# A change to a kernel

A Trainium2 kernel in raw Bass. Each change is traced through the code before it is run; then its result is given, and at the end why.

## The inputs

From the reference program:

~~~python
D_MODEL = 1024
BATCH = 1
SEQ = 128
DEPTH = 2
DEC_BATCH = 1
DEC_SEQ = 512
PAST_LEN = 128
GRID_W = 64
D_MIX = D_MODEL
SSD_WIDTH = D_MIX // 2
SSD_HEAD_DIM = 64
SSD_HEADS = SSD_WIDTH // SSD_HEAD_DIM
SSD_GROUPS = 2
SSD_STATE = 64
SSD_CONV = 5
SSD_CHUNK = 128
SSD_XBC = SSD_WIDTH + 2 * SSD_GROUPS * SSD_STATE
MLA_WIDTH = D_MIX - SSD_WIDTH
MLA_V_DIM = 64
MLA_HEADS = MLA_WIDTH // MLA_V_DIM
MLA_NOPE_DIM = 64
MLA_ROPE_DIM = 32
MLA_Q_RANK = 384
MLA_KV_RANK = 256
ROPE_THETA = 10000.0
Q_BLOCK = 128
D_FF = 2816
N_EXPERTS = 8
TOP_K = 2
D_FF_EXPERT = 1408
N_DENSE_LAYERS = (DEPTH + 1) // 2
N_MOE_LAYERS = DEPTH // 2
N_MOD = 6
EPS = 1e-6
IN_COLS = SSD_WIDTH + SSD_XBC + 2 * SSD_HEADS + MLA_Q_RANK + MLA_KV_RANK + MLA_ROPE_DIM
kernel_name = "hybrid_ssd_mla_prefix_diffusion_step"
~~~

The reference program's inputs, by name, type and shape:

~~~text
x_prompt: float32 [1, 128, 1024]
x_sample: float32 [1, 512, 1024]
cache_ckv: float32 [1, 2, 128, 256]
cache_krope: float32 [1, 2, 128, 32]
state_ssm: float32 [1, 2, 2, 8, 64, 64]
c: float32 [1, 1024]
c_ctx: float32 [1024]
w_mod: float32 [2, 1024, 6144]
b_mod: float32 [2, 6144]
norm_pre_mix: float32 [2, 1024]
norm_post_mix: float32 [2, 1024]
norm_pre_ffn: float32 [2, 1024]
norm_post_ffn: float32 [2, 1024]
w_in: float32 [2, 1024, 1968]
conv_w: float32 [2, 5, 768]
conv_b: float32 [2, 768]
dt_bias: float32 [2, 2, 8]
a_log: float32 [2, 2, 8]
d_skip: float32 [2, 8]
ssd_norm: float32 [2, 512]
q_norm: float32 [2, 384]
w_uq: float32 [2, 384, 768]
kv_norm: float32 [2, 256]
w_ukv: float32 [2, 256, 1024]
mla_norm: float32 [2, 512]
w_out: float32 [2, 1024, 1024]
ffn_w_gate: float32 [1, 1024, 2816]
ffn_w_up: float32 [1, 1024, 2816]
ffn_w_down: float32 [1, 2816, 1024]
moe_router: float32 [1, 1024, 8]
moe_w_gate: float32 [1, 8, 1024, 1408]
moe_w_up: float32 [1, 8, 1024, 1408]
moe_w_down: float32 [1, 8, 1408, 1024]
~~~

## The kernel

This version passes the check below. Parts that the changes do not touch are left out, as marked.

~~~python
import itertools
import math
from contextlib import ExitStack
import concourse.bass as bass
from concourse import mybir
F32 = mybir.dt.float32
F32R = mybir.dt.float32r
U32 = mybir.dt.uint32
ALU = mybir.AluOpType
ACT = mybir.ActivationFunctionType
AX_X = mybir.AxisListType.X
P = 128
# ... lines 13 to 17 left out
TB = T // P
LB = LAT // P
HT = T // 2
SEQ_OF = [0] * LB + [1]
SSDW, NH, HD, NG, NS = 512, 8, 64, 2, 64
# ... lines 23 to 52 left out
    def up(self, n=1):
        self.sent += n
        return self.sem, n
    def at(self, n):
        return self.sem, self.base + n
# ... lines 58 to 65 left out
        self.nc, self.io, self.ctx = nc, io, ctx
# ... lines 67 to 81 left out
        views, at = {}, 0
# ... lines 83 to 98 left out
    def sig(self, name):
        if name not in self.signals:
            if self.free:
                self.signals[name] = self.free.pop()
            else:
                self.made.append(name)
                again = self.made.count(name) - 1
                self.signals[name] = Signal(self.nc, self.ctx, f"{name}_{again}" if again else name)
        return self.signals[name]
# ... lines 108 to 113 left out
def chained(signal):
    count = [0]
    def link(eng, ins):
        count[0] += 1
        ins.then_inc(*signal.up())
        eng.wait_ge(*signal.at(count[0]))
# ... lines 120 to 205 left out
    nc, io = p.nc, p.io
# ... lines 207 to 265 left out
def stage_pre_norm(p, l, which, hT, split=None, weights=None):
# ... lines 267 to 342 left out
class Norm:
    def __init__(self, p, l, which, h, split, junk, diagonal=None, scaled=None, rooms=None):
        self.p, self.l, self.which, self.split, self.junk, self.rooms = p, l, which, split, junk, rooms
# ... lines 346 to 349 left out
        self.squared, self.root, self.rstd_out, self.spread_out, self.turned, self.near, self.far, self.high, self.low = (
# ... lines 351 to 367 left out
    def spread(self, dve, link, b):
# ... lines 369 to 373 left out
        dve.tensor_scalar(self.diagonal[:, b % 2], p.ident[:], p.rstd[:, b:b + 1], None,
                          ALU.mult).then_inc(*self.spread_out.up())
# ... lines 376 to 379 left out
    def scale(self, act, b):
# ... lines 381 to 384 left out
        act.activation(self.scaled, p.x[:, b], ACT.Copy, scale=p.rstd[:, b:b + 1]).then_inc(*self.spread_out.up())
    def turn(self, pe, b, bank):
        pe.wait_ge(*self.spread_out.at(b + 1 - self.closed))
# ... lines 388 to 461 left out
    nc, io = p.nc, p.io
# ... lines 463 to 530 left out
                                last = pe.matmul(p.psum[:, g % 8, 0:HT], mw[:, k, (j % 2) * P:(j % 2 + 1) * P],
                                                 mh[:, k, half * HT:(half + 1) * HT], start=first, stop=final)
                    last.then_inc(*mm.up())
            @block.vector
            def _(dve):
                link = chained(dve_c)
                dve.wait_ge(*pads.at(1))
                for g, (i, j, half) in enumerate(groups[0:by_vector]):
                    dve.wait_ge(*mm.at(g + 1))
                    if half is None:
                        lo, hi = w.PIECES[i]
                        for c0, c1, tile in homes:
                            a, b = max(lo, c0), min(hi, c1)
                            if a < b:
                                last = dve.tensor_copy(tile[:, j, a - c0:b - c0], p.psum[:, g % 8, a - lo:b - lo])
                        last.then_inc(*ev.up())
                        continue
                    if half == 0:
                        dve.tensor_copy(pad[:, j % 2, 2:2 + HT], p.psum[:, g % 8, 0:HT]).then_inc(*ev.up())
                        continue
                    dve.tensor_copy(pad[:, j % 2, 2 + HT:2 + LAT], p.psum[:, g % 8, 0:LAT - HT])
                    dve.tensor_copy(pad[:, j % 2, 6 + LAT:6 + LAT + CTX],
                                    p.psum[:, g % 8, LAT - HT:HT]).then_inc(*ev.up())
                    dve.wait_ge(*ev.at(g + 1))
                    width = PADW - 4
                    if j >= 2:
                        dve.wait_ge(*silu_done.at(j - 1))
                    link(dve, dve.tensor_scalar(acc[:, j % 2], pad[:, j % 2, 0:width], cw[:, j, 0:1], None, ALU.mult))
                    for k in range(1, TAPS):
                        ins = dve.scalar_tensor_tensor(out=acc[:, j % 2], in0=pad[:, j % 2, k:k + width],
                                                       scalar=cw[:, j, k:k + 1], in1=acc[:, j % 2],
                                                       op0=ALU.mult, op1=ALU.add)
                        if k < TAPS - 1:
                            link(dve, ins)
                    ins.then_inc(*conv_done.up())
    for signal in p.stream_signals:
        signal.close()
    p.close_stage()
TINY = 2.0 ** -60
def stage_ssd(p, l, t):
    nc, io = p.nc, p.io
    small, st_in = p.sig("ssd_small_ahead"), p.sig("ssd_state_ahead")
    dve_c = p.sig("dve_chain")
    neg_ready, e_ready, u_ready, ln_ready, dt_ready, lnd_ready, a_exp = (p.sig(n) for n in (
        "ssd_neg", "ssd_exp", "ssd_u", "ssd_ln", "ssd_dt", "ssd_lnd", "ssd_a_exp"))
    la_ps, la_sb, la_exps, bias_ready = (p.sig(n) for n in ("ssd_la_ps", "ssd_la_sb", "ssd_la_exps", "ssd_bias"))
    st_turned, st_kept, turned, xst_dve, xst_act, btok_out = (p.sig(n) for n in (
        "ssd_st_turned", "ssd_st_kept", "ssd_turned", "ssd_xst_dve", "ssd_xst_act", "ssd_btok_out"))
    cb_ps, cb_kept, wx_ready, cs_ps, scanned = (p.sig(n) for n in (
        "ssd_cb_ps", "ssd_cb_kept", "ssd_wx", "ssd_cs_ps", "ssd_scanned"))
    fin_kept, fin_turned, fin_out, fin_stored = (p.sig(n) for n in (
        "ssd_fin_kept", "ssd_fin_turned", "ssd_fin_out", "ssd_fin_stored"))
    lab_ps, dec_ready, s_ready, inter_ps, inter_used, y_ps, y_used = (p.sig(n) for n in (
        "ssd_lab_ps", "ssd_decay", "ssd_scores", "ssd_inter_ps", "ssd_inter_used", "ssd_y_ps", "ssd_y_used"))
    squares, parts_ready = p.sig("pn_squares"), p.sig("silu_parts_ready")
    ahead_in, lat_mean, lat_root = p.sig("at_ahead_in"), p.sig("at_mean"), p.sig("at_root")
    with ExitStack() as own:
        def sb(name, shape):
            return p.sb(f"ssd_{name}{l}", shape, ctx=own)
        btok = sb("btok", [P, TB, P])
        s5 = [P, TB, 2 * NH]
        v, neg, e, u, ln, dt, lnd = (sb(n, s5) for n in ("v", "neg", "e", "u", "ln", "dt", "lnd"))
        by_way = [P, 2, TB, NH]
        da, el, bias = sb("da", by_way), sb("el", by_way), sb("bias", by_way)
        lct = sb("lct", [P, 3, 2, TB, NH])
        la, cd, te = lct[:, 0], lct[:, 1], lct[:, 2]
        ect = sb("ect", [P, 3, 2, TB, NH])
        el, cde, tee = ect[:, 0], ect[:, 1], ect[:, 2]
        cdg = sb("cdg", [P, 2, TB, NH // 2])
        spare = t["room"]
        wx = spare[:, 0:4 * SSDW].rearrange("p (a b c) -> p a b c", a=2, b=2)
        hs = spare[:, 4 * SSDW:4 * SSDW + LB * 512].rearrange("p (b d c) -> p b d c", b=LB, d=2)
        hfin = sb("hfin", [P, 2, 256])
        junk, junk2 = sb("junk", [P, QR]), sb("junk2", [P, KVR])
        cbs = sb("cbs", [P, NG, TB, P])
        t1, t2, t3 = sb("t1", [P, SSDW]), sb("t2", [P, SSDW]), sb("t3", [P, SSDW])
        seg = t["qkv_room"][:, 0:4 * NH * P].rearrange("p (r d h c) -> p r d h c", r=2, d=2, h=NH)
        xbc, z, xst, y = t["xbc"], t["z"], t["xst"], t["y_ssd"]
        dtb, alog, dsk, stl = t["dt_bias"], t["a_log"], t["d_skip"], t["stl"]
        dtr = t["dtcq"][:, :, 0:2 * NH]
# ... lines 611 to 617 stand in the diff
        def natural(tile):
            return tile[:].rearrange("p b (d h) -> p b d h", d=2)
        def by_block(tile):
            return tile.rearrange("p d b h -> p b d h")
        with nc.Block() as block:
            @block.sync
            def _(sp):
                mod.load(sp)
                sp.dma_start(t["past"], io["cache_ckv"][0, l]).then_inc(*ahead_in.up(16))
                sp.dma_start(t["kvrow"], io["kv_norm"][l].partition_broadcast(P)).then_inc(*ahead_in.up(16))
                sp.dma_start(t["cos"], io["rope_cos"].rearrange("(b p) r -> p b r", p=P)).then_inc(*ahead_in.up(16))
                sp.dma_start(t["sin"], io["rope_sin"].rearrange("(b p) r -> p b r", p=P)).then_inc(*ahead_in.up(16))
                sp.wait_ge(*fin_out.at(1))
                for d in range(2):
                    for g in range(2):
                        sp.dma_start(io["new_ssm"][0, l, d, 4 * g:4 * g + 4].rearrange("(j h) q n -> (h q) j n", h=2),
                                     stl[:, d, :, g * NS:(g + 1) * NS]).then_inc(*fin_stored.up(16))
                sp.wait_ge(*fin_stored.at(64))
            @block.scalar
            def _(act):
                act.wait_ge(*small.at(0))
                act.activation(alog[:], alog[:], ACT.Exp).then_inc(*a_exp.up())
                act.wait_ge(*neg_ready.at(1))
                act.activation(e[:], neg[:], ACT.Exp).then_inc(*e_ready.up())
                act.wait_ge(*u_ready.at(1))
                act.activation(ln[:], u[:], ACT.Ln).then_inc(*ln_ready.up())
                act.wait_ge(*lnd_ready.at(1))
                act.activation(lnd[:], lnd[:], ACT.Ln).then_inc(*lnd_ready.up())
                def keep_turned(i):
                    b = turn_order[i]
                    act.wait_ge(*turned.at(i + 1))
                    act.activation(xst[:, b], p.psum[:, b % 4], ACT.Copy).then_inc(*xst_act.up())
                act.wait_ge(*la_sb.at(1))
                act.activation(ect[:], lct[:], ACT.Exp).then_inc(*la_exps.up())
                for i in (2, 3, 4):
                    keep_turned(i)
                act.activation(btok[:, 0:4], p.psum[:, 5].rearrange("p (b c) -> p b c", b=4), ACT.Copy)
                act.activation(btok[:, 4], p.psum[:, 6, 0:P], ACT.Copy).then_inc(*btok_out.up())
                act.wait_ge(*cb_ps.at(1))
                act.activation(cbs[:, :, 0:LB].rearrange("p g b c -> p g (b c)"), p.psum[:, 0:2], ACT.Copy)
                act.activation(cbs[:, :, LB], p.psum[:, 2:4, 0:P], ACT.Copy).then_inc(*cb_kept.up())
                def decays(b, d):
                    act.wait_ge(*lab_ps.at(2 * b + d + 1))
                    for h in range(NH):
                        last = act.activation(seg[:, b % 2, d, h], p.psum[:, 2 * d + h // 4, (h % 4) * P:(h % 4 + 1) * P],
                                              ACT.Exp, bias=bias[:, d, b, h:h + 1])
                    last.then_inc(*dec_ready.up())
                act.wait_ge(*bias_ready.at(1))
                decays(0, 0)
                act.wait_ge(*cs_ps.at(LB))
                act.activation(hfin[:].rearrange("p d c -> p (d c)"), p.psum[:, 7], ACT.Copy).then_inc(*fin_kept.up())
                decays(0, 1)
                act.wait_ge(*fin_turned.at(1))
                act.activation(stl[:], p.psum[:, 4].rearrange("p (d j c) -> p d j c", d=2, j=2),
                               ACT.Copy).then_inc(*fin_out.up())
                for b in range(TB):
                    if b + 1 < TB:
                        if b >= 1:
                            act.wait_ge(*y_ps.at(b))
                        decays(b + 1, 0)
                        decays(b + 1, 1)
                    if b >= 1:
                        act.wait_ge(*squares.at(2 * b))
                    act.activation(junk[:], t["dtcq"][:, b, 2 * NH:], ACT.Square,
                                   accum_out=t["stat"][:, 0, b:b + 1]).then_inc(*squares.up())
                    act.activation(junk2[:], t["ckr"][:, b, 0:KVR], ACT.Square,
                                   accum_out=t["stat"][:, 1, b:b + 1]).then_inc(*squares.up())
                act.wait_ge(*lat_mean.at(1))
                act.activation(t["rstd"][:], t["stat"][:], ACT.Sqrt).then_inc(*lat_root.up())
            @block.tensor
            def _(pe):
                def turn_state(src):
                    for d in range(2):
                        for j in range(2):
                            last = pe.transpose(p.psum[:, 4, (2 * d + j) * P:(2 * d + j + 1) * P], src(d, j), p.ident[:])
                    return last
                for i, b in enumerate(turn_order):
                    if b == 4:
                        pe.wait_ge(*xst_dve.at(1))
                    for f in range(4):
# ... lines 698 to 780 left out
            def _(dve):
# ... lines 782 to 859 left out
                for b in range(TB):
# ... lines 861 to 872 left out
                    link(dve, dve.tensor_tensor(heads(t3[:]), heads(xst[:, b]), dsk[:].to_broadcast([P, NH, HD]), ALU.mult))
                    if b < LB:
                        dve.wait_ge(*inter_ps.at(b + 1))
                        for d, out in enumerate((t1, t2)):
# ... lines 877 to 880 left out
                        link(dve, dve.tensor_tensor(t1[:], t1[:], t2[:], ALU.add))
                        link(dve, dve.tensor_tensor(t3[:], t3[:], t1[:], ALU.add))
# ... lines 883 to 885 left out
                    link(dve, dve.tensor_tensor(t3[:], t3[:], p.psum[:, 4], ALU.add))
                    dve.tensor_tensor(y[:, b], t3[:], z[:, b], ALU.mult).then_inc(*y_used.up())
# ... lines 888 to 902 left out
    nc, io = p.nc, p.io
# ... lines 904 to 1315 left out
def gate_rows(p, pe, l, which, gr_ps, gr_ev, first_bank=0):
# ... lines 1317 to 1321 left out
def stage_out_proj(p, l, t, h, ahead=None, r=None):
    nc, io = p.nc, p.io
# ... lines 1324 to 1327 left out
    gr_ps, gr_ev, mm, sq2, m2, r2, res = (p.sig(n) for n in (
        "gate_ps", "gate_out", "out_ps", "out_squares", "out_mean", "out_root", "residual"))
    dve_c, padded, spent = p.sig("dve_chain"), p.sig("router_padded"), p.sig("out_spent")
    with ExitStack() as own:
# ... lines 1332 to 1340 left out
        norm = Norm(p, l, 1, h, l % 2 == 0, used_up, scaled=scaled)
# ... lines 1342 to 1350 left out
        with nc.Block() as block:
            @block.sync
            def _(sp):
# ... lines 1354 to 1359 left out
                if r:
# ... lines 1361 to 1363 left out
                    for b in range(TB - 1):
                        sp.wait_ge(*res.at(b + 1))
                        sp.dma_start(r["kept_x"][b * P:(b + 1) * P], p.x[:, b]).then_inc(*p.sig("x_kept").up(16))
# ... lines 1367 to 1371 left out
            def _(act):
# ... lines 1373 to 1407 left out
                for b in range(TB - 1):
# ... lines 1409 to 1412 left out
                    act.wait_ge(*m2.at(b + 1))
# ... lines 1414 to 1460 left out
            def _(dve):
# ... lines 1462 to 1466 left out
                    dve.tensor_tensor(w_lo[:, i], raw(i), w_hi[:, i].bitcast(F32), ALU.subtract).then_inc(*lo_done.up())
                dve.wait_ge(*landed[0].at(0))
                dve.wait_ge(*landed[1].at(0))
                def take_turned(b):
                    dve.wait_ge(*tr.at(b + 1))
                    for k in range(KD):
                        last = dve.tensor_scalar(yf[:, b % 2, k],
                                                 p.psum[:, 2 * (b % 2) + k // 4, (k % 4) * P:(k % 4 + 1) * P],
                                                 gain[:, k:k + 1], None, ALU.mult)
                    last.then_inc(*ev.up())
                    dve.wait_ge(*ev.at(b + 1))
                    if b >= 2:
                        dve.wait_ge(*mm.at(2 * (b - 1)))
                    link(dve, dve.tensor_copy(y_hi[:, b % 2], yf[:, b % 2]))
                    dve.tensor_tensor(y_lo[:, b % 2], yf[:, b % 2], y_hi[:, b % 2].bitcast(F32),
                                      ALU.subtract).then_inc(*y_out.up())
                split_lo(0)
                take_turned(0)
                dve.wait_ge(*sq.at(1))
                dve.tensor_scalar(stat[:, LB], stat[:, LB], 1.0 / SSDW, EPS, ALU.mult, ALU.add).then_inc(*mean.up())
                split_lo(1)
                for i in range(2, 4):
                    dve.wait_ge(*landed[i].at(16))
                    split_lo(i)
                dve.wait_ge(*gr_ev.at(1))
                for b in range(TB - 1):
                    take_turned(b + 1)
                    if b == 0:
                        dve.wait_ge(*root.at(1))
                        dve.reciprocal(rstd[:, LB], rstd[:, LB]).then_inc(*rs.up())
                    else:
                        norm.take_near(dve, b - 1, 2 * (b % 2))
                    take_residual(p, dve, link, b, sums(b), rows, upd, stat2, rstd2, sq2.at(2 * b + 2), m2, r2.at(b + 1), res)
                    if b >= 1 and norm.split:
                        norm.keep_low(dve, b - 1)
                    norm.invert(dve, b)
                norm.take_near(dve, TB - 2, 2 * ((TB - 1) % 2))
                if norm.split:
                    norm.keep_low(dve, TB - 2)
                if ahead:
                    dve.wait_ge(*spent.at(1))
                    dve.wait_ge(ahead.hi_done, 1)
                    ahead.low(dve, 0)
    p.close_stage()
    norm.closed = TB - 1
    b = TB - 1
    def square_last(act):
        act.activation(used_up[:, 0:512], p.psum[:, 4 + 2 * (b % 2) + 1], ACT.Square,
                       accum_out=stat2[:, b, 1:2]).then_inc(*sq2.up())
        act.wait_ge(*m2.at(1))
        act.activation(rstd2[:, b:b + 1], stat2[:, b, 0:1], ACT.Sqrt).then_inc(*r2.up())
    def residual_last(dve, link):
        take_residual(p, dve, link, b, sums(b), rows, upd, stat2, rstd2, sq2.at(1), m2, r2.at(1), res)
    return norm, res, square_last, residual_last
def take_residual(p, dve, link, b, src, rows, upd, stat2, rstd2, squared, m2, rooted, res):
    s = SEQ_OF[b]
    dve.wait_ge(*squared)
    link(dve, dve.tensor_tensor(stat2[:, b, 0:1], stat2[:, b, 0:1], stat2[:, b, 1:2], ALU.add))
    dve.tensor_scalar(stat2[:, b, 0:1], stat2[:, b, 0:1], 1.0 / D, EPS, ALU.mult, ALU.add).then_inc(*m2.up())
    dve.wait_ge(*rooted)
    link(dve, dve.reciprocal(rstd2[:, b:b + 1], rstd2[:, b:b + 1]))
    link(dve, dve.scalar_tensor_tensor(
        out=upd[:, b % 2].rearrange("p (a c) -> p a c", a=2), in0=src, scalar=rstd2[:, b:b + 1],
        in1=rows[:, s].rearrange("p (a c) -> p a c", a=2), op0=ALU.mult, op1=ALU.mult))
    dve.tensor_tensor(p.x[:, b], p.x[:, b], upd[:, b % 2], ALU.add).then_inc(*res.up())
I32 = mybir.dt.int32
SL = P
MAX_BLOCKS = (2 * T - NE) // SL + NE
SLOT_ROWS = (MAX_BLOCKS + 2) * SL
SCATTERS = [(j, b) for j in range(2) for b in range(TB)]
LATE_ROOM = 20
def scatter_rows(pool, r, j, b):
    pool.indirect_dma_start(
        out=r["slots"], out_offset=bass.IndirectOffsetOnAxis(ap=r["slot"][:, j, b:b + 1], axis=0),
        in_=r["ht"][:, b], in_offset=None).then_inc(r["dispatched"], 16)
def router_programs(p, l, hT, r, last):
    nc, io = p.nc, p.io
    r_in, lg_ps, lg_rows, lg_turned, best, e2_done, turned_act, iota_done, pos_ps, ht_ps = (
        p.sig(n) for n in ("router_in", "router_ps", "router_rows", "router_turned", "router_best", "router_exp",
                           "router_ht_act", "router_iota", "router_pos", "router_ht_ps"))
    mask_ready, strict_ready = p.sig("router_mask"), p.sig("router_strict")
    spread, rest_rows, slot_ready = p.sig("router_spread"), p.sig("router_rest_rows"), p.sig("router_slot")
    dve_c, x_kept, rest_ps = p.sig("dve_chain"), p.sig("x_kept"), p.sig("router_rest_ps")
    table_ready, routed, chosen_ps = p.sig("router_table"), p.sig("router_over"), p.sig("ex_x_turned")
    norm, x_done, square_last, residual_last = last
    ht, wr = r["ht"], r["wr"]
    cursor = [r["raw_at"] + 4 * D * LATE_ROOM]
    def sb(name, shape, dt=F32):
        at = cursor[0]
        cursor[0] += -(-4 * math.prod(shape[1:]) // 32) * 32
        return p.placed(f"rt_{name}{l}", shape, dt, at)
    rows = sb("rows", [P, T])
    lg, top = sb("lg", [P, TB, NE]), sb("top", [P, TB, 8])
    idx, idf = sb("idx", [P, TB, 8], U32), sb("idf", [P, TB, 8])
    full = (T + SL - 1) // SL
    iota, iota_b, iota_n = sb("iota", [P, NE]), sb("iota_b", [P, MAX_BLOCKS]), sb("iota_n", [P, full])
    strict, iota_s, one_hot = sb("strict", [P, P]), sb("iota_s", [P, SL]), sb("one_hot", [P, TB, SL])
    diff, e2 = sb("diff", [P, TB]), sb("e2", [P, TB])
    hit = sb("hit", [P, 2, TB, NE])
    mask = sb("mask", [P, TB + 1, NE])
    first_place = sb("first_place", [P, TB])
    place, chosen = sb("place", [P, TB, NE]), sb("chosen", [P, 2, TB, NE])
    slot_f = sb("slot_f", [P, 2, TB])
    over = sb("over", [P, NE, full])
    nb, end = sb("nb", [P, NE]), sb("end", [P, NE])
    start = sb("start", [P, NE])
    before = sb("before", [P, MAX_BLOCKS, NE])
    eb, fresh, after = sb("eb", [P, MAX_BLOCKS]), sb("fresh", [P, MAX_BLOCKS]), sb("after", [P, 1])
# ... lines 1575 to 1591 stand in the diff
                      allow_small_or_imprecise_dtypes=True).then_inc(*iota_done.up())
        pool.tensor_tensor(strict[:], p.tri[:, 0], p.ident[:], ALU.subtract).then_inc(*strict_ready.up())
        pool.wait_ge(r["cleared"], 16 * (MAX_BLOCKS + 1))
        pool.wait_ge(*slot_ready.at(1))
        pool.wait_ge(*turned_act.at(TB))
        for j, b in SCATTERS:
            scatter_rows(pool, r, j, b)
    def on_tensor(pe):
        pe.wait_ge(*r_in.at(0))
        def logits(bank, lo, hi):
            for turn in range(2):
                for g in range(4):
                    last = pe.matmul(p.psum[32 * g:32 * (g + 1), bank, 0:hi - lo], wr[:, 4 * turn + g, :],
                                     hT[:, 4 * turn + g, lo:hi], start=(turn == 0), stop=(turn == 1))
            return last
        def turn_logits(b):
            return pe.transpose(p.psum[:, 2 + b // 4, (b % 4) * P:(b % 4 + 1) * P], rows[:, b * P:(b + 1) * P],
                                p.ident[:])
        def turn_rows(b):
            if b >= 2:
                pe.wait_ge(*turned_act.at(b - 1))
            for k in range(KD):
                last = pe.transpose(p.psum[:, rows_bank(b) + k // 4, (k % 4) * P:(k % 4 + 1) * P],
                                    hT[:, k, b * P:(b + 1) * P], p.ident[:])
            last.then_inc(*ht_ps.up())
        logits(0, 0, 512).then_inc(*lg_ps.up())
        turn_rows(0)
        pe.wait_ge(*lg_rows.at(1))
        for b in range(LB):
            last = turn_logits(b)
        last.then_inc(*lg_turned.up())
        pe.wait_ge(*x_done.at(1))
        turn_rows(1)
        norm.turn(pe, LB, 0)
        pe.wait_ge(*norm.near.at(1))
        pe.wait_ge(*norm.far.at(1))
        logits(1, 512, T).then_inc(*rest_ps.up())
        pe.wait_ge(*rest_rows.at(1))
        turn_logits(LB).then_inc(*lg_turned.up())
        turn_rows(2)
        turn_rows(3)
        pe.wait_ge(*mask_ready.at(1))
        pe.wait_ge(*strict_ready.at(1))
        n = (TB + 1) * NE
        pe.matmul(p.psum[:, 0, 0:n], strict[:], mask[:].rearrange("p b e -> p (b e)"), start=True, stop=False)
        for j in range(TB):
            last = pe.matmul(p.psum[:, 0, (j + 1) * NE:n], p.ones[:], insert_dim(mask[:, j], 1, TB - j),
                             start=False, stop=(j == TB - 1))
        last.then_inc(*pos_ps.up())
        turn_rows(LB)
        pe.wait_ge(*turned_act.at(TB))
        pe.wait_ge(*spread.at(1))
        for half in range(2):
            for k in range(4):
                for b in range(TB):
                    first = (4 * half + k) * P
                    last = pe.matmul(p.psum[:, 6 + half, k * P:(k + 1) * P], ht[:, b, first:first + P],
                                     one_hot[:, b], start=(b == 0), stop=(b == TB - 1))
            last.then_inc(*chosen_ps.up())
        pe.wait_ge(*table_ready.at(1))
    def on_scalar(act):
        def take_rows(b):
            act.wait_ge(*ht_ps.at(b + 1))
            for half in range(2):
                last = act.activation(ht[:, b, half * 512:(half + 1) * 512], p.psum[:, rows_bank(b) + half], ACT.Copy)
# ... lines 1657 to 1665 stand in the diff
            take_rows(b)
        act.wait_ge(*best.at(1))
        act.activation(e2[:], diff[:], ACT.Exp).then_inc(*e2_done.up())
        act.wait_ge(*table_ready.at(1))
    def on_vector(dve, spare_time):
        link = chained(dve_c)
        dve.memset(mask[:, TB], 0.0)
        residual_last(dve, link)
        dve.wait_ge(*lg_ps.at(1))
        dve.tensor_copy(rows[:, 0:512], p.psum[:, 0]).then_inc(*lg_rows.up())
        norm.invert(dve, LB)
        def two_best(b):
            link(dve, dve.max(top[:, b], lg[:, b]))
            link(dve, dve.max_index(idx[:, b], top[:, b], lg[:, b]))
        dve.wait_ge(*lg_turned.at(1))
        link(dve, dve.tensor_reduce(lg[:, 0:4], p.psum[:, 2].rearrange("p (b g c) -> p b c g", b=4, g=4)[:, :, 0:NE],
                                    AX_X, ALU.add))
        two_best(0)
        two_best(1)
        norm.take_near(dve, LB, 0)
        two_best(2)
        two_best(3)
        spare_time()
        dve.wait_ge(*lg_turned.at(2))
        link(dve, dve.tensor_reduce(lg[:, 4], p.psum[:, 3, 0:P].rearrange("p (g c) -> p c g", g=4)[:, 0:NE],
                                    AX_X, ALU.add))
        two_best(LB)
        link(dve, dve.tensor_copy(idf[:], idx[:]))
        dve.tensor_tensor(diff[:], top[:, :, 1], top[:, :, 0], ALU.subtract).then_inc(*best.up())
        dve.wait_ge(*iota_done.at(4))
        for n in range(2):
            link(dve, dve.tensor_tensor(hit[:, n], insert_dim(iota[:], 1, TB),
                                        idf[:, :, n].to_broadcast([P, TB, NE]), ALU.is_equal))
        dve.tensor_tensor(mask[:, 0:TB], hit[:, 0], hit[:, 1], ALU.add).then_inc(*mask_ready.up())
        dve.wait_ge(*pos_ps.at(1))
        counts = p.psum[:, 0, 0:TB * NE].rearrange("p (b e) -> p b e", b=TB)
        link(dve, dve.tensor_copy(first_place[:], counts[:, :, 0]))
        for b in range(TB):
            last = dve.tensor_scalar(one_hot[:, b], iota_s[:], first_place[:, b:b + 1], mask[:, b, 0:1], ALU.is_equal, ALU.mult)
        last.then_inc(*spread.up())
        link(dve, dve.tensor_tensor(over[:], p.psum[:, 0, TB * NE:(TB + 1) * NE].to_broadcast([P, NE, full]),
                                    insert_dim(iota_n[:], 1, NE), ALU.is_gt))
        link(dve, dve.tensor_reduce(nb[:], over[:], AX_X, ALU.add))
        link(dve, dve.tensor_scalar(nb[:, 0:1], nb[:, 0:1], 1.0, None, ALU.max))
        link(dve, dve.tensor_tensor_scan(end[:], p.ones[:, 0:NE], nb[:], 0.0, ALU.mult, ALU.add))
        link(dve, dve.tensor_tensor(start[:], end[:], nb[:], ALU.subtract))
        link(dve, dve.tensor_scalar(start[:], start[:], float(SL), float(SL), ALU.mult, ALU.add))
        link(dve, dve.tensor_tensor(place[:], counts, insert_dim(start[:], 1, TB), ALU.add))
        link(dve, dve.tensor_tensor(chosen[:], hit[:], insert_dim(place[:], 1, 2), ALU.mult))
        link(dve, dve.tensor_reduce(slot_f[:], chosen[:], AX_X, ALU.add))
        dve.tensor_copy(r["slot"][:], slot_f[:]).then_inc(*slot_ready.up())
        link(dve, dve.tensor_tensor(before[:], insert_dim(end[:], 1, MAX_BLOCKS),
                                    iota_b[:].to_broadcast([P, MAX_BLOCKS, NE]), ALU.is_le))
        link(dve, dve.tensor_reduce(eb[:], before[:], AX_X, ALU.add))
        link(dve, dve.tensor_scalar(eb[:], eb[:], float(NE - 1), None, ALU.min))
        dve.memset(fresh[:, 0:1], 0.0)
        dve.tensor_scalar(after[:], end[:, NE - 1:NE], 1.0, None, ALU.subtract)
        link(dve, dve.tensor_tensor(fresh[:, 1:], eb[:, 1:], eb[:, 0:MAX_BLOCKS - 1], ALU.not_equal))
        dve.tensor_copy(r["table"][:, 0:MAX_BLOCKS], eb[0:1, :])
        dve.tensor_copy(r["table"][:, MAX_BLOCKS:2 * MAX_BLOCKS], fresh[0:1])
        dve.tensor_copy(r["table"][:, 2 * MAX_BLOCKS:2 * MAX_BLOCKS + 1], end[0:1, NE - 1:NE])
        dve.tensor_copy(r["table"][:, 2 * MAX_BLOCKS + 1:2 * MAX_BLOCKS + 2], after[0:1]).then_inc(*table_ready.up())
        dve.wait_ge(*e2_done.at(1))
        share = r["share"]
        link(dve, dve.tensor_scalar(share[:, 0], e2[:], 1.0, None, ALU.add))
        link(dve, dve.reciprocal(share[:, 0], share[:, 0]))
        dve.tensor_tensor(share[:, 1], e2[:], share[:, 0], ALU.mult).then_inc(*routed.up())
        dve.wait_ge(*table_ready.at(1))
    return on_sync, on_pool, on_tensor, on_scalar, on_vector
GW = 256
GROUPS = [(c, min(c + GW, FE), D // (2 * (min(c + GW, FE) - c))) for c in range(0, FE, GW)]
NGR = len(GROUPS)
GROUP_PIECES = [(g, j) for g, (_, _, deep) in enumerate(GROUPS) for j in range(KD // deep)]
GROUP_LAST = [max(i for i, (of, _) in enumerate(GROUP_PIECES) if of == g) for g in range(NGR)]
GU = len(GROUP_PIECES)
EXPERT_PIECES = GU + FT
RING = 4
WHOLE_F = 1
SPLIT_F = FT - WHOLE_F
SPLIT = GU + SPLIT_F
SPLIT_GROUPS = SPLIT_F * P // GW
LANDINGS = [(0, 1), (1, 2), (2, 4), (4, 8), (8, 12), (12, 16), (16, 20), (20, 22), (22, 26), (26, SPLIT), (SPLIT, EXPERT_PIECES)]
LANDING_OF = [n for n, (lo, hi) in enumerate(LANDINGS) for _ in range(lo, hi)]
EARLY = 20
def expert_room(p, r, i):
    return p.x[:, i] if i < TB else r["raw"][:, i - TB]
def expert_piece(io, e, i):
    if i < GU:
        return io["moe_gate_up"][bass.ds(e, 1), i].rearrange("o p c -> p (o c)")
    f = i - GU
    return io["moe_w_down"][0, bass.ds(e, 1), f * P:(f + 1) * P, :].rearrange("o p c -> p (o c)")
def stage_routed_experts(p, l, hT, r, last):
    nc, io = p.nc, p.io
    sem = p.sig
    N, WG = EXPERT_PIECES, NGR - SPLIT_GROUPS
    raw_in = [sem(f"ex_raw_in{first}_") for first, _ in LANDINGS]
# ... lines 1762 to 1770 left out
    with ExitStack() as own:
        def sb(name, shape, dt=F32):
            return p.sb(f"ex_{name}{l}", shape, dt, ctx=own)
        at = r["at"]
# ... lines 1775 to 1784 left out
        def raw_of(i):
            return expert_room(p, r, i)
        def slot_rows(first):
            return r["slots"][bass.ds(first, SL)]
        def n_blocks(eng):
            return eng.value_load(r["table"][0:1, 2 * MAX_BLOCKS:2 * MAX_BLOCKS + 1], min_val=1, max_val=MAX_BLOCKS)
        with nc.Block() as block:
            @block.sync
            def _(sp):
# ... lines 1794 to 1801 left out
                for i in range(EARLY, N):
                    sp.dma_start(raw_of(i), expert_piece(io, 0, i)).then_inc(*raw_in[LANDING_OF[i]].up(16))
                with sp.Fori(0, MAX_BLOCKS - 1) as b:
                    with sp.If(b < others):
# ... lines 1806 to 1809 left out
                        for i in range(N):
# ... lines 1811 to 1814 left out
                            sp.dma_start(raw_of(i), expert_piece(io, e, i),
                                         cond=fresh).then_inc(*raw_in[LANDING_OF[i]].up(16))
# ... lines 1817 to 1819 left out
                sp.dma_start(p.x[:], r["kept_x"].rearrange("(b p) d -> p b d", p=P)).then_inc(*x_back.up(16))
# ... lines 1821 to 1826 left out
            def _(act):
# ... lines 1828 to 1838 left out
                with act.Fori(0, MAX_BLOCKS) as b:
                    with act.If(b < n):
# ... lines 1841 to 1854 left out
                        for i in range(SPLIT):
                            lo, hi = LANDINGS[LANDING_OF[i]]
                            act.wait_ge(*raw_in[LANDING_OF[i]].at(16 * (hi - lo) * (b + 1)))
# ... lines 1858 to 1884 left out
            def _(pe):
# ... lines 1886 to 1894 left out
                with pe.Fori(0, MAX_BLOCKS) as b:
                    with pe.If(b < n):
# ... lines 1897 to 1925 left out
                        for f in range(FT):
# ... lines 1927 to 1930 left out
                            else:
                                lo, hi = LANDINGS[LANDING_OF[i]]
                                pe.wait_ge(*raw_in[LANDING_OF[i]].at(16 * (hi - lo) * (b + 1)))
# ... lines 1934 to 2000 left out
    nc, io = p.nc, p.io
# ... lines 2002 to 2073 left out
class DenseWeights:
    RING = 6
    def __init__(self, p, l, room, at):
# ... lines 2077 to 2081 left out
        self.landed = [sem(f"ex_raw_in{r}") for r in range(2)]
# ... lines 2083 to 2112 left out
    nc, io = p.nc, p.io
# ... lines 2114 to 2119 left out
    before, x_done, square_last, residual_last = last
# ... lines 2121 to 2129 left out
    norm = Norm(p, l + 1, 0, h, True, junk, scaled=scaled, rooms=acc)
    norm.closed = -1
# ... lines 2132 to 2401 left out
def build(nc, io):
    with ExitStack() as ctx:
# ... lines 2404 to 2411 left out
        r = {"kept_x": nc.dram_tensor("kept_x", (T, D), F32, kind="Internal").ap(),
# ... lines 2413 to 2495 left out
def kernel(**inputs):
# ... lines 2497 to 2506 left out
    io = {}
    for name, a in arrays.items():
        io[name] = nc.dram_tensor(name, a.shape, mybir.dt.from_np(a.dtype), kind="ExternalInput").ap()
    for name, shape in _OUTS.items():
        io[name] = nc.dram_tensor(f"out_{name}", shape, F32, kind="ExternalOutput").ap()
# ... lines 2512 to 2514 left out
~~~

## The check

Each version is built for the chip and then run in the instruction-level simulator with its race detector on. The run must end, and the outputs must be finite and agree with the reference within bounds. A version can fail by a data race, a semaphore race, a deadlock, NaN or inf, wrong values, a read of memory that it has not written, or a refusal by the build. The simulator fills memory that was never written with NaN and refuses most reads of bytes that still belong to an earlier tile.

## Change 1, to the kernel above

~~~diff
--- before.py
+++ after.py
@@ -611,7 +611,7 @@
         mod = Modulation(p, modulation_units(l)[0], 7, own, f"ssd{l}", 8)
         turn_order = (0, 3, 1, 2, 4)
         act_blocks = (1, 2, 4)
-        plan = (("t0", "m1"), ("t1", "m2"), ("t2",), ("m3",), ("t3",), ("m4",), ("t4",), ("m5",), ("t5", "m6"), ("t6",))
+        plan = (("t0", "m1"), ("t1", "m2"), ("t2",), ("m3",), ("t3",), ("m4",), ("t4",), ("m5",), ("t5",), ("m6", "t6"))
         def mod_steps(slot):
             return [UNIT_STEPS * int(item[1]) + s for item in plan[slot]
                     for s in (range(MM_STEPS) if item[0] == "m" else (MM_STEPS,))]
@@ -1575,17 +1575,15 @@
     assert cursor[0] <= r["raw_at"] + 4 * D * (EXPERT_PIECES - TB)
     def rows_bank(b):
         return 6 - 2 * (b % 2)
+    def fetch_first(eng, i):
+        eng.dma_start(expert_room(p, r, i), expert_piece(io, 0, i)).then_inc(
+            *p.sig(f"ex_raw_in{LANDINGS[LANDING_OF[i]][0]}_").up(16))
     def on_sync(sp):
         sp.wait_ge(*x_kept.at(0))
-        for i in [*range(TB - 1), *range(TB, EARLY), TB - 1]:
+        for i in [*range(TB - 1), *range(TB, EARLY)]:
             if i == TB + 3:
                 sp.wait_ge(*x_done.at(1))
-                sp.dma_start(r["kept_x"][(TB - 1) * P:TB * P], p.x[:, TB - 1]).then_inc(*x_kept.up(16))
-            if i == TB - 1:
-                sp.wait_ge(*x_kept.at(16))
-                sp.wait_ge(*norm.spread_out.at(1))
-            sp.dma_start(expert_room(p, r, i), expert_piece(io, 0, i)).then_inc(
-                *p.sig(f"ex_raw_in{LANDINGS[LANDING_OF[i]][0]}_").up(16))
+            fetch_first(sp, i)
     def on_pool(pool):
         for tile, n, step in ((iota, NE, 1), (iota_b, MAX_BLOCKS, 1), (iota_n, full, SL), (iota_s, SL, 1)):
             pool.iota(tile[:], pattern=[[step, n]], base=0, channel_multiplier=0,
@@ -1657,9 +1655,13 @@
             last.then_inc(*turned_act.up())
         square_last(act)
         norm.statistics(act, LB, x_done.at(1))
+        act.dma_start(r["kept_x"][LB * P:TB * P], p.x[:, LB]).then_inc(*x_kept.up(16))
         norm.scale(act, LB)
         take_rows(0)
         norm.take_far(act, LB, 0)
+        act.wait_ge(*x_kept.at(16))
+        act.wait_ge(*norm.spread_out.at(1))
+        fetch_first(act, LB)
         act.wait_ge(*rest_ps.at(1))
         act.activation(rows[:, 512:T], p.psum[:, 1, 0:T - 512], ACT.Copy).then_inc(*rest_rows.up())
         for b in range(1, TB):
~~~

### Trace

1. The diff, hunk by hunk.
 - Hunk 1: in `plan` of `stage_ssd`, slot 8 changes from ("t5","m6") to ("t5",), and slot 9 from ("t6",) to ("m6","t6").
 - Hunk 2: a new helper `fetch_first(eng, i)` holds the old load of expert piece i, with its `ex_raw_in…_` increment of 16. `on_sync` loses piece 4, the store of `p.x[:, 4]` to `kept_x`, and the waits `x_kept.at(16)` and `norm.spread_out.at(1)`.
 - Hunk 3: `on_scalar` gains that store (+16 on `x_kept`) after `norm.statistics`. After `take_far` it gains the two waits and `fetch_first(act, LB)`.

2. Hunk 1, run by hand. `mod_steps` emits UNIT_STEPS*i+s for "m" items and UNIT_STEPS*i+MM_STEPS for "t" items.
 - Slots 0 to 7 are untouched.
 - Before, slot 8 gave t5, then the matmul steps of unit 6, and slot 9 gave t6. After, slot 8 gives t5, and slot 9 gives the steps of unit 6 and then t6.
 - The joined sequence is the same, m6 still precedes t6, and there are still ten slots.
 - Could the later m6 steps meet another use of their bank? The slot callers and `Modulation` are left out, so no fault can be shown here. Step order, which sets the counts, is preserved.

3. Sizes and names in hunk 2. SEQ is 128 and DEC_SEQ is 512, so TB is 5 and LB is 4. `expert_room(p, r, 4)` is `p.x[:, 4]`, since 4 < TB. `LANDING_OF[4]` is 3, the landing (4, 8), so the signal is `ex_raw_in4_`. The helper is defined before both callers and uses `io`, `p` and `r`, bound in the enclosing function. `range(LB * P, TB * P)` is rows 512 to 640, the same rows as before.

4. The landing count. SP sends pieces 5, 6 and 7 (48) and Activation sends piece 4 (16). The first-block wait is 16*(8-4)*1 = 64.
 - Could 64 be met without piece 4? Only if a next-block increment came early. That needs SP to refetch pieces of landing 3 before they are used, and the guard lines in the loop are left out. The first round still sends exactly 64, so `raw_in[LANDING_OF[i]].at(16 * (hi - lo) * (b + 1))` needs all four pieces.

5. Is the store on the Activation queue ordered after the write of `p.x[:, 4]`? The write is the final `tensor_tensor(p.x[:, b], …).then_inc(*res.up())` in `take_residual`. `norm.statistics(act, LB, x_done.at(1))` is handed that wait and stands just ahead of the store. Its body is left out, but it must read x after that write, and the queue issues in order. A DMA from Activation is a hardware-descriptor DMA, a legal issuer for a plain fp32 copy.

6. Does the load into `p.x[:, 4]` wait for its readers?
 - The store reads those bytes, and `act.wait_ge(*x_kept.at(16))` stands before `fetch_first(act, LB)`. With four earlier stores of 16, that level is 80 in total, so it needs every store.
 - `norm.scale` reads `p.x[:, b]` and increments `spread_out`. With `norm.closed` = 4, `at(4 + 1 - 4)` is `at(1)`, which the new wait names.
 - The statistics read is earlier on the same engine. This load is ordered.

7. Can Activation hang on the new waits? `x_kept.at(16)` needs stores that are already issued, and `spread_out.at(1)` needs its own earlier `scale`. PE waits on `norm.far`, which `take_far` feeds before the new waits. No cycle appears. SP keeps `x_done.at(1)` at i == 8, which the vector engine feeds.

8. SP lost its wait on `x_kept.at(16)`, yet it later reads `kept_x` back with `sp.dma_start(p.x[:], r["kept_x"]…)`. The path would run: store landed, Activation wait, piece 4 load, landing wait at 64, use of the pieces, then SP. The SP waits before the reload are left out. The waits on landing 3 stand in the printed consumer loop, so the first half of the path exists. No fault is shown.

9. Now the other wait on `x_kept`, the unchanged `sp.wait_ge(*x_kept.at(0))`. `at(n)` is `self.base + n`, and `at(0)` asks for everything sent in earlier stages, as with `small.at(0)`. `stage_out_proj` sends 16 for each b in `range(TB - 1)`: four stores, 64 above the stage's starting level. The wait is therefore met at 64, and it guards the overwriting of `p.x[:, 0]` to `p.x[:, 3]` by pieces 0 to 3.

10. Who can raise `x_kept` while that wait is pending?
 - Before the change, the fifth increment was issued by SP itself, at i == 8, after SP had passed `at(0)`. Only the four stores could meet 64.
 - After it, the fifth comes from Activation. Its predecessors are `square_last`, `norm.statistics` and `x_done`. These rest on `sq2`, `m2`, `r2` and `res`, exchanged between Activation and Vector. None depends on SP having passed `x_kept.at(0)`.

11. Is there another link from SP to Activation ahead of the store? A block boundary lies before both, so it orders neither against the other. `take_rows` and `rest_ps` come later on Activation. The printed loads of expert pieces from SP in this stage feed only the landing signals, awaited after routing. SP lines before `on_sync` are left out, but nothing they signal can report a later wait as passed.

12. Numbers for the bad case: stores 0, 1 and 2 have landed (48), store 3 is still reading `p.x[:, 3]`, and the Activation store of block 4 lands: 48 + 16 = 64. SP then passes and may load piece 3 over bytes still being read. The Trainium skill's DMA page says completion is not FIFO even per issuing engine, and that two DMAs in flight sharing one semaphore can fill each other's count. Here they also come from two queues. Unless an unprinted line of `stage_out_proj` already waits for all 64, which would leave `at(0)` idle, nothing closes this.

13. Weighing. Hunk 1 keeps its sequence, and the landing and `p.x[:, 4]` orders hold. The fault is the `x_kept` increment from Activation, unordered with SP's wait at 64. It is an ordering fault in the semaphore itself, met at the start of the routed stage, ahead of the data race on `p.x[:, 3]` that it would permit. The values would probably be right in a typical simulated timing. The forecast is a semaphore race report.

Verdict before the run: it fails with a semaphore race (chance of passing: 17 in 100).

### Result

The version failed with a semaphore race.

~~~text
SemaphoreRace: Activation (I-13874) increments semaphore 243:x_kept from 64 to 80 and is not ordered after SP (I-13218)'s wait for it >= 64, which can be met by SP (I-12269) (incremented it to 16), SP (I-12271) (incremented it to 32), SP (I-12273) (incremented it to 48), SP (I-12275) (incremented it to 64) and also by SP (I-12271) (incremented it to 32), SP (I-12273) (incremented it to 48), SP (I-12275) (incremented it to 64) and this update: on hardware the wait may pass after either.
~~~

## Trying a fix

Steps 9 to 12 of the trace found this fault. I-13874 is Activation's block-4 store, taking `x_kept` from 64 to 80; I-13218 is SP's `x_kept.at(0)` wait at 64; I-12269 to I-12275 are the four earlier stores. The new store must follow those four.

~~~diff
--- before.py
+++ after.py
@@ -1656,4 +1656,5 @@
         square_last(act)
         norm.statistics(act, LB, x_done.at(1))
+        act.wait_ge(*x_kept.at(0))
         act.dma_start(r["kept_x"][LB * P:TB * P], p.x[:, LB]).then_inc(*x_kept.up(16))
         norm.scale(act, LB)
~~~

Activation now waits for 64 before it issues the fifth store, so the increment to 80 follows all four that SP's wait counts. The four stores were issued in the previous stage, so the new wait closes no cycle, and no count or room changes. The remaining risk is a second fault in left-out lines: the moved unit 6 steps, the refetch guards of landing 3, or the order of the final `kept_x` reload. A pass is likely. Chance of passing: 86 in 100.

The patched version passed the check.

The pass confirms that the fifth increment, once ordered after the four that SP's wait counts, races no more; the patched version was not run on a chip. The patch cures the fault. It keeps all three hunks, but gives up the overlap of the fifth store with the four earlier ones, and holds `norm.scale` and `take_rows(0)` on Activation behind the same wait. No run tested hunk 1 alone.

## Why change 1 failed

The rule behind the message, whose second half the passing patch uses, is this: an increment that a wait for at least a count did not count is safe when it is ordered after the wait, or after the increments that the wait counted. Before the change, SP's program order placed the fifth store after its own `sp.wait_ge(*x_kept.at(0))`, and nothing else was needed.

On a chip (not run) SP's wait could pass while one of the four stores is still reading its tile. The store and the load that follows it are both on SP's queue, and within one ring a later packet's write comes after an earlier packet's read. The saved tile, and so the residual reloaded from `kept_x`, could be wrong only where the store and the load move the same bytes through different DMA engines, and no run shows that they do.

The trace in hindsight. The forecast was right, by the true cause. Step 12 decided it, resting on steps 9 and 10. Step 6's total agrees with the message. The message's second set leaves out the first store, where the example in step 12 leaves out the last. Step 12 also does not weigh the order within one ring.

Steps 2, 4, 5 and 8 rested partly on left-out lines: the `Modulation` slots, the refetch guard, the body of `statistics` and the waits before the reload. The result settles step 12's doubt: no unprinted wait for all four stores ordered the new increment. The pass of the patched version, which keeps hunk 1 and the moved load, shows no checker objection to the places in steps 2, 4, 6 and 8.

To carry over. When an instruction that increments a shared semaphore moves to another engine's queue, list every wait on that semaphore and check whether the moved increment can replace an earlier one in meeting a lower threshold. The old queue's program order may have been the only thing preventing it.
